# A change to a kernel

A Trainium2 kernel in raw Bass. Each change is traced through the code before it is run; then its result is given, and at the end why.

## The inputs

From the reference program:

~~~python
D_MODEL = 1024
BATCH = 1
SEQ = 256
DEPTH = 1
CHUNK = 64
N_META = 16
HEAD_DIM = 64
Q_BLOCK = 128
POOL_WINDOWS = (2, 4, 8, 16)
N_POOL_GROUPS = 4
POOL_WIDTH = D_MODEL // 4
POOL_GROUP = POOL_WIDTH // N_POOL_GROUPS
FOX_HEADS = (3 * D_MODEL // 8) // HEAD_DIM
FOX_WIDTH = FOX_HEADS * HEAD_DIM
SB_HEADS = (3 * D_MODEL // 8) // HEAD_DIM
SB_WIDTH = SB_HEADS * HEAD_DIM
MIX_WIDTH = POOL_WIDTH + FOX_WIDTH + SB_WIDTH
IN_WIDTH = POOL_WIDTH + 3 * FOX_WIDTH + FOX_HEADS + 3 * SB_WIDTH
IN_SPLITS = (
    POOL_WIDTH,
    POOL_WIDTH + FOX_WIDTH,
    POOL_WIDTH + 2 * FOX_WIDTH,
    POOL_WIDTH + 3 * FOX_WIDTH,
    POOL_WIDTH + 3 * FOX_WIDTH + FOX_HEADS,
    POOL_WIDTH + 3 * FOX_WIDTH + FOX_HEADS + SB_WIDTH,
    POOL_WIDTH + 3 * FOX_WIDTH + FOX_HEADS + 2 * SB_WIDTH,
)
D_FF = ((8 * D_MODEL // 3 + 255) // 256) * 256
EPS = 1e-6
DEPTH_2 = 2
D_FF_2 = 4 * D_MODEL
CONV_CH = D_MODEL // 2
CONV_WIDTH = 31
ATTN_HEAD_DIM = 64
MOBA_BLOCK = 256
def setup_inputs(seed=0):
    out = dict(first_inputs(seed))
    for name, value in second_inputs(seed + 1).items():
        if name != "x":
            out[name + "_2"] = value
    return out
def setup_inputs(seed=0):
    import zlib
    import numpy as np
    out = dict(_drawn_inputs(seed))
    spreads = {}
    factors = {'mix_norm_2': 2.914,
     'ab_ln_g_2': 13.902,
     'ab_ln_b_2': 29.233,
     'c_conv_b_2': 22.279,
     'c_b_r_2': 64.0,
     'c_b_i_2': 28.981,
     'mlp_norm_2': 5.035}
    for name, (base, spread) in spreads.items():
        noise = np.random.default_rng([zlib.crc32(name.encode()), seed]).standard_normal(out[name].shape)
        drawn = base * np.exp(spread * noise) if base else spread * noise
        out[name] = __import__('jax').numpy.asarray(drawn.astype(out[name].dtype))
    for name, factor in factors.items():
        out[name] = (out[name] * factor).astype(out[name].dtype)
    return out
~~~

## The kernel

This version passes the check below. Parts that the changes do not touch are left out, as marked.

~~~python
from contextlib import ExitStack
import concourse.bass as bass
from concourse import mybir
F32 = mybir.dt.float32
F32R = mybir.dt.float32r
ALU = mybir.AluOpType
ACT = mybir.ActivationFunctionType
AX = mybir.AxisListType.X
P = 128
DM = 1024
KC = DM // P
SEQ = 256
NMETA = 16
T1 = NMETA + SEQ
# ... lines 15 to 22 left out
CONV_T = 31
CONV_C = 4
SHIFTS = 4
CONV_Q = 8
CONV_X = SEQ + SHIFTS * (CONV_Q - 1)
LRU_T = 4
# ... lines 29 to 31 left out
R = 4
LOOKAHEAD = R - 1
FINAL_D = 5
FINAL_PAIRS = 3
WARM_UP = 16
PIECES = KC // 2
IN1 = 0
OUT1 = IN1 + 21
MLP1 = OUT1 + KC
IN2 = MLP1 + 3 * FF1
MLP2 = IN2 + 20 + KC
IN3 = MLP2 + 2 * FF2
OUT3 = IN3 + 16
MLP3 = OUT3 + KC
NSLABS = MLP3 + 2 * FF2
EARLY = tuple(n + i for n in (IN1, MLP1, IN2, MLP2, IN3, MLP3) for i in range(2)) + (IN2 - 1, IN3 - 1)
QF, KF, VF, PU, QS, KS, VS = 0, 3, 6, 9, 11, 14, 17
def in1_scale(d):
    return QSCALE if QF <= d < KF or QS <= d < KS else 1.0
def in1_lo(d):
    return NMETA if QF < d < KF or QS <= d < KS else 0
IN1_ORDER = (QF, KF, VF, QF + 1, KF + 1, VF + 1, QF + 2, KF + 2, VF + 2, PU, PU + 1, QS, KS, KS + 1, VS, QS + 1, KS + 2,
             VS + 1, VS + 2, QS + 2)
FOX_READY = 7
ROW1_SLOT = 14
SB_SCORES, SB_SUMS, SB_VALUES = {8: 0, 11: 1, 14: 2}, {10: 0, 13: 1, 16: 2}, {13: 0, 15: 1, 18: 2}
SB_LN, SB_SP, SB_HI, SB_W = SB_SCORES, {9: 0, 12: 1, 15: 2}, {9: 0, 12: 1, 15: 2}, {11: 0, 14: 1, 17: 2}
FOX_COPY, FOX_STAT, FOX_NORM = {7: 0, 11: 1, 15: 2}, {8: 0, 12: 1, 16: 2}, {10: 0, 13: 1, 17: 2}
# ... lines 60 to 65 stand in the diff
CONV_CHUNK = 3
CAT2_STEP = {12: 0, 13: 1, 15: 2, 16: 3, 17: 4}
OUT2_STEP = {13: 0, 14: 1, 16: 2, 17: 3, 18: 4}
OUT2_ORDER = (4, 5, 6, 0, 1, 2, 3, 7)
LN_MEAN_STEP, LN_VAR_STEP = 9, 10
IN3_ORDER = tuple(range(8, 16)) + tuple(range(8))
E_IN1 = 0
E_MLP1 = E_IN1 + 21
E_IN2 = E_MLP1 + 2 * FF1
E_MLP2 = E_IN2 + 20
E_IN3 = E_MLP2 + FF2
E_MLP3 = E_IN3 + 16
(ACC_OUT1, ACC_MLP1, ACC_OUT2, ACC_MLP2, ACC_OUT3, ACC_MLP3) = range(6)
(A_NORM1, A_MIX1, A_NORM2, A_MIX0, A_CAT2, A_MLP0, A_MIXC, A_LRU, A_MLPC) = range(9)
(F_MIX1, F_CAT2, F_CONV, F_LRU) = range(4)
(N_NORM1, N_NORM2, N_MIX0, N_MLP0, N_MIXC, N_MLPC, N_FINAL) = range(7)
RS0 = (0, 1, 2, 4, 5, 6, 7)
# ... lines 83 to 89 stand in the diff
GAIN = {N_NORM1: COL["norm1"], N_NORM2: COL["norm2"], N_MIX0: G_PROD, N_MLP0: COL["mlp_norm_2"],
        N_MIXC: COL["mix_norm_2"] + KC, N_MLPC: COL["mlp_norm_2"] + KC, N_FINAL: COL["final_norm_2"]}
SBQ = (0, 112, 240)
SBC = (0, 256, 400)
SBN = (256, 144, 16)
SBW = 416
FOX_S, MOBA_S = FOX_HEADS, MOBA_HEADS
FOX_U, MOBA_U = 2 * FOX_S, 2 * MOBA_S
FL_P = HD + FOX_HEADS
FOX_N = (NMETA + P, NMETA + SEQ)
FOX_TILES = ((P, NMETA), (P, P, NMETA))
MOBA_N = (P, 2 * P)
MOBA_TILES = ((P,), (P, P))
def build(nc, slabs, xT, par_in, fbias_in, poolw_in, gatew_in, convw_in, out):
    with ExitStack() as ctx:
        def sb(name, shape, dt=F32):
            return ctx.enter_context(nc.sbuf_tensor(name, shape, dt))
        def sem(name):
            return ctx.enter_context(nc.semaphore(name))
        bank = [ctx.enter_context(nc.psum_tensor(f"bank{i}", [P, 512], F32)) for i in range(8)]
        gemm_bank = bank[0:2]
        acc_bank = bank[2:6]
        stat_bank = bank[6]
        aux_bank = bank[7]
        def half(b, j):
            return b[:, SEQ * (j % 2):SEQ * (j % 2) + SEQ]
        def slot_bank(u):
            return acc_bank[3] if u % 2 else gemm_bank[0]
# ... lines 118 to 125 left out
        af = sb("af", [P, KC, SEQ])
# ... lines 127 to 133 left out
        r1 = sb("r1", [P, SEQ])
        proj = sb("proj", [P, 20, T1])
        hidhi = sb("hidhi", [P, 4, SEQ], F32R)
        hidlo = sb("hidlo", [P, 4, SEQ], F32R)
        tri_r = sb("tri_r", [P, P], F32R)
        ones_r = sb("ones_r", [P, P], F32R)
        par = sb("par", [P, PAR_N + KC])
# ... lines 141 to 147 left out
        dist = sb("dist", [P, 2, SEQ])
# ... lines 149 to 156 left out
        hidg = ssb[:, :, 0:SEQ]
        hidu = prob[:, 0:2, 0:SEQ]
        probT = sb("probT", [P, 2, 3 * P])
        y = sb("y", [P, KC, SEQ])
        hid, hid2 = y[:, 0:2, :], y[:, 2:4, :]
        zpad = sb("zpad", [P, CONV_C, CONV_X + SHIFTS])
        t8 = sb("t8", [P, KC, SEQ])
        cv = t8[:, 0:CONV_C, :]
        n_convw, n_zsh = CONV_C * 4 * CONV_Q * 32, CONV_C * 4 * CONV_X
        shared = sb("shared", [P, n_convw + n_zsh])
        convw = shared[:, 0:n_convw].rearrange("p (k g q m) -> p k g q m", k=CONV_C, g=4, q=CONV_Q)
        zsh = shared[:, n_convw:n_convw + n_zsh].rearrange("p (k g x) -> p k g x", k=CONV_C, g=4)
# ... lines 169 to 182 left out
        pd = first_only(P, 2, SEQ)
        sbz = [first_only(P, 2, SBW) for _ in range(2)]
        sbt, sbs = first_only(P, 2, SBW), first_only(P, 2, SBW)
        sbhi, sblo = (t[:, :, :].rearrange("p a b -> p (a b)")[:, 0:2 * SBW].rearrange("p (a b) -> p a b", a=2)
                      for t in (hidhi, hidlo))
        lam = sb("lam", [P, 4, KC])
        raw_loaded = [sem(f"raw_loaded{s}") for s in range(R)]
        piece_loaded = [[sem(f"piece_loaded{b}_{i}") for i in range(PIECES)] for b in range(2)]
        piece_hi, piece_lo = sem("piece_hi"), sem("piece_lo")
        hi_done, lo_done, slab_used = sem("hi_done"), sem("lo_done"), sem("slab_used")
        gemm_evac, acc_ready, prod_ready = sem("gemm_evac"), sem("acc_ready"), sem("prod_ready")
        x_loaded = [sem(f"x_loaded{i}") for i in range(KC // 2)]
        par_loaded, small_loaded = sem("par_loaded"), sem("small_loaded")
        consts, gprod = sem("consts"), sem("gprod")
        h_ready, h_final = sem("h_ready"), sem("h_final")
        sq_ready, sum_ready, stat_ready, rstd_ready = sem("sq_ready"), sem("sum_ready"), sem("stat_ready"), sem("rstd_ready")
        var2_ready = sem("var2_ready")
        af_ready, ahi_ready, alo_ready = sem("af_ready"), sem("ahi_ready"), sem("alo_ready")
        act_hid, hid_hi, hid_lo = sem("act_hid"), sem("hid_hi"), sem("hid_lo")
        fl_x, fl_ln, cum_ready, cum_t = sem("fl_x"), sem("fl_ln"), sem("cum_ready"), sem("cum_t")
        vT, v_ready = sem("vT"), sem("v_ready")
        s_ready, s_biased, m_ready, p_ready = sem("s_ready"), sem("s_biased"), sem("m_ready"), sem("p_ready")
        p_normed, pT, pT_copied, o_ready = sem("p_normed"), sem("pT"), sem("pT_copied"), sem("o_ready")
        o_copied = sem("o_copied")
        fox_T, fox_T_copied = sem("fox_T"), sem("fox_T_copied")
        z_ready, z_masked, z_ln, l_ready, r_ready = (sem("z_ready"), sem("z_masked"), sem("z_ln"), sem("l_ready"),
                                                     sem("r_ready"))
        sb_ones, sb_hi, sb_lo, sb_sq = sem("sb_ones"), sem("sb_hi"), sem("sb_lo"), sem("sb_sq")
        sb_stat, sb_std = sem("sb_stat"), sem("sb_std")
        r_masked, w_ready, sbo_ready, sbo_copied = sem("r_masked"), sem("w_ready"), sem("sbo_ready"), sem("sbo_copied")
        pool_d, pool_mixed = sem("pool_d"), sem("pool_mixed")
# ... lines 214 to 220 stand in the diff
        lam_ln, lam_ready, tap0 = sem("lam_ln"), sem("lam_ready"), sem("tap0")
        lru_sum, lru_gate, lru_exp, lru_aa, lru_m2 = sem("lru_sum"), sem("lru_gate"), sem("lru_exp"), sem("lru_aa"), sem("lru_m2")
        lru_root, lru_gelu, lru_ix, pad0 = sem("lru_root"), sem("lru_gelu"), sem("lru_ix"), sem("pad0")
        dve_chain, act_chain, pool_chain = sem("dve_chain"), sem("act_chain"), sem("pool_chain")
        scaled, fin_ready, stored = sem("scaled"), sem("fin_ready"), sem("stored")
        gatew = vtok[:, :, :].rearrange("p a b -> p (a b)")[:, 0:2 * DM].rearrange("p (g c t) -> p g c t", g=2, c=KC)
        flat = proj[:, :, :].rearrange("p c t -> p (c t)")
        sb_bank = (aux_bank, gemm_bank[1])
        sbo_bank = (half(gemm_bank[0], 0), half(gemm_bank[0], 1), half(aux_bank, 0))
        sbs_bank = (half(gemm_bank[0], 0), half(gemm_bank[0], 1), half(aux_bank, 1))
        consts_done = 13
        def hid_buf(f, last):
            return 2 if f == last else f % 2
        def row_operand(s, k):
            if s == A_LRU and k < 2:
                return hidhi[:, k, :], hidlo[:, k, :]
            return ahi[:, k, NMETA:], alo[:, k, NMETA:]
        block = ctx.enter_context(nc.Block())
        @block.sync
        def _(sp):
            sp.dma_start(h[:, 0:2, :], xT[:, 0:2, :]).then_inc(x_loaded[0], 16)
            for i in range(PIECES):
                for b in range(2):
                    sp.dma_start(raw[:, b, 2 * i:2 * i + 2, :], slabs[b][:, 2 * i:2 * i + 2, :]).then_inc(piece_loaded[b][i], 16)
            for s in range(2, R):
                sp.dma_start(raw[:, s, :, :], slabs[s]).then_inc(raw_loaded[s], 16)
            with sp.Fori(1, NSLABS // R) as it:
                for s in range(R):
# ... lines 249 to 258 left out
        def _(pool):
# ... lines 260 to 267 left out
            def pair_sums(i, lo=NMETA, n=KC // 2):
                for j in range(n):
                    pool.wait_ge(sq_ready, KC * i + 2 * j + 2)
                    a, b = sq[:, 2 * j, lo:], sq[:, 2 * j + 1, lo:]
                    pool.tensor_tensor(t8[:, j, :] if i == N_MIX0 else a, a, b, ALU.add).then_inc(sum_ready, 1)
# ... lines 273 to 282 left out
            step(pool.memset(block64[:, :], 0.0))
            step(pool.memset(block64[0:HD, 0:HD], 1.0))
            step(pool.memset(block64[HD:P, HD:P], 1.0))
            pool.memset(zero6[:, :], 0.0).then_inc(consts, 1)
            step(pool.memset(tri[:, :], 1.0))
            select(tri[:, :], ALU.is_ge, 0.0, 0, [[-1, P]], 1)
            step(pool.memset(fmask[:, :, :], 0.0))
            select(fmask[:, :, :], ALU.is_ge, -BIG, NMETA, [[P, 2], [-1, T1]], 1)
            step(pool.memset(sbneg[:, :], 0.0))
            for i in range(3):
                select(sbneg[:, SBC[i]:SBC[i] + SBN[i]], ALU.is_gt, -BIG, NMETA + SBQ[i] - P * i, [[1, SBN[i]]], -1)
            step(pool.iota(dist[:, :, :], pattern=[[P, 2], [-1, SEQ]], base=0, channel_multiplier=1,
                           allow_small_or_imprecise_dtypes=True))
            select(dist[:, :, :], ALU.is_ge, BIG, 0, [[P, 2], [-1, SEQ]], 1)
            step(pool.memset(zpad[:, :, CONV_T - 1 + SEQ:], 0.0))
            pool.memset(zpad[:, :, 0:CONV_T - 1], 0.0).then_inc(consts, 1)
            pool.wait_ge(gemm_evac, E_IN1 + 2 + IN1_ORDER.index(PU + 1))
            u_ = proj[:, PU:PU + 2, :]
            step(pool.tensor_tensor(win[:, :, 1:], u_[:, :, 1:], u_[:, :, 0:T1 - 1], ALU.add))
            step(pool.tensor_tensor(win2[:, :, 3:], win[:, :, 3:], win[:, :, 1:T1 - 2], ALU.add))
            step(pool.tensor_tensor(win[:, 1, 7:], win2[:, 1, 7:], win2[:, 1, 3:T1 - 4], ALU.add))
            pool.tensor_tensor(win2[:, 1, 15:], win[:, 1, 15:], win[:, 1, 7:T1 - 8], ALU.add).then_inc(pool_d, 1)
            pair_sums(N_NORM2)
            for k in range(CONV_C):
                pool.dma_start(convw[:, k, :, :, :], convw_in[:, k, :, :, :]).then_inc(convw_loaded, 16)
            pair_sums(N_MIX0)
            for i in range(CONV_C):
                k = GLU_ORDER[i]
# ... lines 311 to 316 stand in the diff
                        pool.dma_start(zsh[32 * s:32 * s + 32, k, g, :], zpad[32 * g:32 * g + 32, k, s:s + CONV_X])\
                            .then_inc(z_shifted[i], 16)
            pool.wait_ge(o_ready, FOX_S + MOBA_S)
            for g in range(2):
                pool.dma_start(gatew[:, g, :, :], gatew_in[g]).then_inc(gatew_loaded, 16)
            pair_sums(N_MLP0)
            pair_sums(N_MIXC)
            for j in range(KC):
                pool.wait_ge(lru_gate, 2 * j + 2)
                pool.tensor_tensor(y[:, j, :], y[:, j, :], af[:, j, :], ALU.mult).then_inc(lru_ix, 1)
            for j in range(KC):
                pool.wait_ge(lru_exp, j + 1)
                pool.tensor_tensor(sq[:, j, NMETA:], proj[:, 8 + j, NMETA:], proj[:, 8 + j, NMETA:], ALU.mult).then_inc(lru_aa, 1)
            pair_sums(N_MLPC)
            pair_sums(N_FINAL, n=FINAL_PAIRS)
        @block.scalar
        def _(act):
            chain = [0]
            def link(ins):
                chain[0] += 1
                ins.then_inc(act_chain, 1)
                act.wait_ge(act_chain, chain[0])
            act.dma_start(par[:, 0:PAR_N], par_in).then_inc(par_loaded, 16)
            for c in range(2, KC, 2):
                act.dma_start(h[:, c:c + 2, :], xT[:, c:c + 2, :]).then_inc(x_loaded[c // 2], 16)
            act.dma_start(fbias[:, :], fbias_in).then_inc(small_loaded, 16)
            act.dma_start(poolw[:, :, :], poolw_in).then_inc(small_loaded, 16)
            def split(n, q=0):
# ... lines 345 to 356 left out
            def residual_hi(i, lo=NMETA):
                for k in range(KC):
                    act.wait_ge(h_ready, KC * (i - 1) + k + 1)
                    if i < N_FINAL:
                        g = GAIN[i] + k
                        act.activation(ahi[:, k, lo:], h[:, k, lo:], ACT.Copy, scale=par[:, g:g + 1]).then_inc(ahi_ready, 1)
# ... lines 363 to 369 left out
            def inverse_root(dst, tmp, src, n, least=eps):
                link(act.activation(tmp, src, ACT.Ln, bias=least[:, 0:1], scale=1.0 / n))
# ... lines 372 to 382 left out
            def probabilities(s, s0, keys):
                for hd in range(2):
# ... lines 385 to 388 left out
                    elif s >= 2:
# ... lines 390 to 411 left out
            for i in range(PIECES):
                act.wait_ge(x_loaded[i], 16)
                for k in (2 * i, 2 * i + 1):
                    g = GAIN[N_NORM1] + k
                    act.activation(ahi[:, k, :], h[:, k, :], ACT.Copy, scale=par[:, g:g + 1]).then_inc(ahi_ready, 1)
# ... lines 417 to 425 left out
            for n in range(IN1, IN1 + FOX_READY + 1):
                split_ahead(n)
                if n == IN1 + 2:
                    act.wait_ge(fl_x, 1)
                    link(act.activation(lf[:, 1, :], lf[:, 0, :], ACT.Abs))
                    link(act.activation(lf[:, 2, :], lf[:, 1, :], ACT.Exp, scale=-1.0))
# ... lines 432 to 437 left out
            for u in range(ROW1_SLOT + KC):
# ... lines 439 to 443 left out
                elif u >= ROW1_SLOT:
# ... lines 445 to 486 left out
                if u in SB_LN:
# ... lines 488 to 491 left out
                    link(act.activation(sbt, sbz[p % 2], ACT.Abs))
                    link(act.activation(sbt, sbt, ACT.Exp, scale=-1.0))
# ... lines 494 to 499 left out
            norm_factor(N_NORM2, stat_bank[:, 0:SEQ])
# ... lines 501 to 524 left out
            inverse_root(rstd[:, NMETA:], std[:, NMETA:], std[:, NMETA:], DM, eps2).then_inc(rstd_ready, 1)
            act.wait_ge(rstd_ready, RS0[N_MIX0] + 1)
            inverse_root(r1[:, :], std[:, NMETA:], half(stat_bank, 0), DM).then_inc(rstd_ready, 1)
            for i in range(len(IN2_FIRST)):
                split_ahead(IN2 + i)
                if i in (1, 3, 5, 7):
                    k = GLU_ORDER[i // 2]
                    act.wait_ge(gemm_evac, E_IN2 + i + 1)
                    act.activation(sq[:, k, NMETA:], proj[:, 4 + k, NMETA:], ACT.Sigmoid).then_inc(glu, 1)
            exp_ln_tables()
            n = IN2 + len(IN2_FIRST)
            for u in range(MOBA_U + 3):
                if u in IN2_STEP or u in OUT2_STEP:
                    split_ahead(n)
                    n += 1
                if u == max(IN2_STEP) + 1:
                    act.wait_ge(slab_used, OUT2)
                    operand_hi(A_CAT2, F_CAT2, CAT2_STEP[u])
                if u % 2 == 0:
                    if 1 <= u // 2 <= MOBA_S:
                        transposed(u // 2 - 1, FOX_S, moba_copies)
                    if u % 4 == 0 and u < MOBA_U:
                        pair = u // 4
                        act.wait_ge(vT, 7 + pair)
                        act.activation(vtok[:, 0:2, P * pair:P * pair + P],
                                       acc_bank[2][:, 0:2 * P].rearrange("p (g d) -> p g d", g=2), ACT.Copy).then_inc(v_ready, 1)
                    if u // 2 < MOBA_S:
                        probabilities(u // 2, FOX_S, MOBA_N)
                if u >= 6 and u % 4 == 2:
# ... lines 554 to 562 stand in the diff
                        act.wait_ge(ln_dev, k + 1)
                        act.activation(sq[:, k, NMETA:], cv[:, k, :], ACT.Square).then_inc(ln_sq, 1)
                if u == LN_VAR_STEP:
                    act.wait_ge(ln_var, 1)
                    inverse_root(r1[:, :], std[:, NMETA:], half(acc_bank[3], 1), CONV_C * P).then_inc(ln_std, 1)
                if u == MOBA_U:
                    for k in range(CONV_C):
                        g, b = COL["ab_ln_g_2"] + k, COL["ab_ln_b_2"] + k
                        act.wait_ge(ln_norm, k + 1)
                        act.activation(af[:, CONV_CHUNK + k, :], cv[:, k, :], ACT.Silu, scale=par[:, g:g + 1], bias=par[:, b:b + 1])\
                            .then_inc(af_ready, 1)
                if u in CAT2_STEP and u > max(IN2_STEP) + 1:
                    operand_hi(A_CAT2, F_CAT2, CAT2_STEP[u])
            for i in range(max(CAT2_STEP.values()) + 1, KC):
                operand_hi(A_CAT2, F_CAT2, i)
                split_ahead(OUT2 + i)
            exp_ln_tables()
            link(act.activation(lam[:, 0, :], par[:, COL["c_lambda_2"]:COL["c_lambda_2"] + KC], ACT.Abs))
            link(act.activation(lam[:, 1, :], lam[:, 0, :], ACT.Exp, scale=-1.0))
            act.activation(lam[:, 2, :], lam[:, 1, :], ACT.Ln, bias=1.0).then_inc(lam_ln, 1)
            residual_hi(N_MLP0)
            squares()
            split_early(MLP2)
            norm_factor(N_MLP0, stat_bank[:, 0:SEQ])
            def squared_relu(f, n, e0, q=0, row=True):
                split_ahead(n, q)
                act.wait_ge(gemm_evac, e0 + f + 1 + 2 * q)
                if f == 2:
# ... lines 591 to 609 left out
            norm_factor(N_MIXC, stat_bank[:, 0:SEQ])
            def gates(k):
                act.wait_ge(lru_sum, k + 1)
                for g, (dst, name) in enumerate(((sq[:, k, NMETA:], "c_b_r_2"), (y[:, k, :], "c_b_i_2"))):
                    b = COL[name] + k
                    act.activation(dst, half(acc_bank[k % 4], g), ACT.Sigmoid, bias=par[:, b:b + 1]).then_inc(lru_gate, 1)
# ... lines 616 to 622 left out
            for i in range(2 * KC):
                if IN3 + i < OUT3 - 1:
                    split_ahead(IN3 + i)
                if i < KC:
                    w, b = COL["c_conv_w_2"] + KC * (LRU_T - 1) + i, COL["c_conv_b_2"] + i
                    act.wait_ge(gemm_evac, E_IN3 + i + 1)
                    act.activation(af[:, i, :], proj[:, 8 + i, NMETA:], ACT.Identity, scale=par[:, w:w + 1],
                                   bias=par[:, b:b + 1]).then_inc(tap0, 1)
# ... lines 631 to 655 left out
            norm_factor(N_MLPC, stat_bank[:, 0:SEQ])
            squared_relu_mlp(MLP3, E_MLP3)
            residual_hi(N_FINAL)
            for k in range(FINAL_D, KC):
                g = GAIN[N_FINAL] + k
                act.activation(af[:, k, :], h[:, k, NMETA:], ACT.Copy, scale=par[:, g:g + 1]).then_inc(scaled, 1)
            norm_factor(N_FINAL, stat_bank[:, 0:SEQ])
        @block.vector
        def _(dve):
            chain = [0]
            def link(ins):
                chain[0] += 1
                ins.then_inc(dve_chain, 1)
                dve.wait_ge(dve_chain, chain[0])
# ... lines 670 to 685 left out
            def residual_lo(i, s, k, lo=NMETA):
                g = GAIN[i] + k
                dve.wait_ge(ahi_ready, KC * s + k + 1)
                dve.scalar_tensor_tensor(alo[:, k, lo:], h[:, k, lo:], par[:, g:g + 1], ahi[:, k, lo:].bitcast(F32),
                                         ALU.mult, ALU.subtract).then_inc(alo_ready, 1)
            def acc_add(m, n, i, s):
                for j in range(KC):
# ... lines 693 to 696 left out
                    dve.tensor_tensor(h[:, j, NMETA:], half(acc_bank[j // 2], j), h[:, j, NMETA:], ALU.add)\
# ... lines 698 to 701 left out
            def take(n, src, d, scale=1.0, lo=NMETA, ahead=True):
                dve.wait_ge(slab_used, n + 1)
                dve.scalar_tensor_tensor(proj[:, d, lo:], src[:, lo:T1], scale, rstd[:, lo:],
                                         ALU.mult, ALU.mult).then_inc(gemm_evac, 1)
# ... lines 706 to 718 left out
            def normalized(s, s0, keys):
                n, u = keys[s % 2], 2 * s
                dve.wait_ge(p_ready, 2 * (s0 + s) + 2)
                link(dve.reciprocal(rinv[:, u:u + 2], rsum[:, u:u + 2]))
                for hd in range(2):
                    pr = prob[:, 2 * (s % 2) + hd, 0:n]
                    dve.tensor_scalar(pr, pr, rinv[:, u + hd:u + hd + 1], None, ALU.mult).then_inc(p_normed, 1)
# ... lines 726 to 732 left out
            g0, g1 = COL["final_norm"], COL["mix_norm_2"]
            dve.tensor_tensor(par[:, G_PROD:G_PROD + KC], par[:, g0:g0 + KC], par[:, g1:g1 + KC], ALU.mult).then_inc(gprod, 1)
            link(dve.tensor_tensor(gg[:, :], par[:, g0:g0 + KC], par[:, g0:g0 + KC], ALU.mult))
# ... lines 736 to 751 left out
            dve.tensor_tensor(lf[:, 4, :], gemm_bank[0][0:FL_P, 0:T1], rstd[0:FL_P, :], ALU.mult).then_inc(gemm_evac, 1)
            dve.wait_ge(gemm_evac, E_IN1 + 1)
            dve.tensor_scalar(lf[:, 0, :], lf[:, 4, :], fbias[:, 0:1], None, ALU.add).then_inc(fl_x, 1)
            split_ahead(IN1)
            for n in range(IN1 + 1, IN1 + FOX_READY + 1):
                d = IN1_ORDER[n - IN1 - 1]
                take(n, in1_bank(n - IN1), d, in1_scale(d), in1_lo(d))
                if n == IN1 + 5:
                    dve.wait_ge(fl_ln, 1)
                    link(dve.scalar_tensor_tensor(lf[:, 1, :], lf[:, 0, :], 0.0, lf[:, 3, :], ALU.min, ALU.subtract))
                    dve.wait_ge(consts, consts_done)
                    dve.tensor_tensor_scan(cum[:, :], lf[:, 1, :], zero6[:, :], 0.0, ALU.add, ALU.add).then_inc(cum_ready, 1)
                if n in (IN1 + 6, IN1 + 7):
                    for k in range(4 * (n - IN1 - 6), 4 * (n - IN1 - 5)):
                        dve.tensor_scalar(gmat[:, k, :], ones[:, :], gg[:, k:k + 1], None, ALU.mult).then_inc(gprod, 1)
            def fox_bias(s, hd, dst):
                t, n = s % 2, FOX_N[s % 2]
                c = FOX_HEADS * t + 2 * (s // 2) + hd
                return dve.scalar_tensor_tensor(dst, acc_bank[hd][:, 0:n], cumT[:, c:c + 1], fmask[:, t, 0:n],
                                                ALU.add, ALU.add)
            dve.wait_ge(cum_t, 1)
            dve.tensor_scalar(cumT[:, :], aux_bank[:, 0:2 * FOX_HEADS], 1.0, None, ALU.mult).then_inc(cum_t, 1)
            dve.wait_ge(cum_t, 2)
            def head_norm(k):
                g = COL["fox_out_gain"] + k
                dve.scalar_tensor_tensor(af[:, 2 + k, :], y[:, 2 + k, :], par[:, g:g + 1], sq[:, k, NMETA:],
                                         ALU.mult, ALU.mult).then_inc(af_ready, 1)
            for u in range(ROW1_SLOT + KC):
# ... lines 780 to 789 left out
                if u in SB_SCORES:
# ... lines 791 to 794 left out
                    for hd in range(2):
                        ins = dve.tensor_tensor(sbz[p % 2][:, hd, :], sb_bank[hd][:, 0:SBW], sbneg[:, :], ALU.add)
                    ins.then_inc(z_masked, 1)
                if u in SB_SP:
# ... lines 799 to 802 left out
                    dve.scalar_tensor_tensor(sbs, sbz[p % 2], 0.0, sbt, ALU.max, ALU.add).then_inc(l_ready, 1)
# ... lines 804 to 809 left out
                if u == 7:
                    dve.wait_ge(pool_mixed, 1)
                    for c in range(2):
                        g = COL["pool_scale"] + c
                        dve.tensor_scalar(af[:, c, :], half(aux_bank, c), par[:, g:g + 1], None, ALU.mult).then_inc(af_ready, 1)
# ... lines 815 to 823 left out
                if u == 6:
                    dve.wait_ge(pool_d, 1)
                    for w, buf, p0, c in ((2, win, 0, 0), (4, win2, HD, 0), (8, win, 0, 1), (16, win2, HD, 1)):
                        ins = dve.scalar_tensor_tensor(pd[p0:p0 + HD, c, :], buf[p0:p0 + HD, c, NMETA:], 1.0 / w,
                                                       proj[p0:p0 + HD, PU + c, NMETA:], ALU.mult, ALU.subtract)
# ... lines 829 to 837 left out
            def swiglu(f, n, q=0, row=True):
                dve.wait_ge(slab_used, n + 1 + 12 * q)
                src = aux_bank if f == 1 else gemm_bank[0]
                dve.tensor_tensor(hidg[:, f % 2, :], src[:, NMETA:T1], rstd[:, NMETA:], ALU.mult).then_inc(gemm_evac, 1)
                split_ahead(n, 3 * q)
                dve.wait_ge(slab_used, n + 2 + 12 * q)
                dve.tensor_tensor(hidu[:, f % 2, :], gemm_bank[1][:, NMETA:T1], rstd[:, NMETA:], ALU.mult).then_inc(gemm_evac, 1)
                dve.wait_ge(gemm_evac, E_MLP1 + 2 * f + 2 + 8 * q)
                dve.wait_ge(act_hid, f + 1 + 4 * q)
                dve.tensor_tensor(hid2[:, f % 2, :], hidu[:, f % 2, :], hid[:, f % 2, :], ALU.mult).then_inc(prod_ready, 1)
                dve.wait_ge(hid_hi, f + 1 + 4 * q)
                b = hid_buf(f, FF1 - 1)
                dve.tensor_tensor(hidlo[:, b, :], hid2[:, f % 2, :], hidhi[:, b, :].bitcast(F32),
                                  ALU.subtract).then_inc(hid_lo, 1)
                split_ahead(n + 1, 3 * q)
                if f >= 1 and row:
                    split_ahead(n + 2, 3 * q)
            swiglu(0, MLP1)
            swiglu(1, MLP1 + 2)
            with dve.Fori(0, (FF1 - 6) // 4) as it:
                for j in range(4):
                    swiglu(2 + j, MLP1 + 5 + 3 * j, it)
            swiglu(FF1 - 4, IN2 - 13)
            swiglu(FF1 - 3, IN2 - 10)
            swiglu(FF1 - 2, IN2 - 7, row=False)
            swiglu(FF1 - 1, IN2 - 5)
            split_ahead(IN2 - 2)
            acc_add(ACC_MLP1, IN2 - 1, N_MIX0, A_MIX0)
            split_early(IN2)
            dve.wait_ge(stat_ready, N_MIX0 + 1)
            link(dve.tensor_scalar(std[:, NMETA:], half(stat_bank, 0), EPS, None, ALU.mult))
            dve.tensor_tensor(std[:, NMETA:], half(stat_bank, 1), std[:, NMETA:], ALU.add).then_inc(var2_ready, 1)
            dve.wait_ge(rstd_ready, RS0[N_MIX0] + 1)
            def final_residual(k):
                if k == 0:
                    dve.wait_ge(rstd_ready, RS0[N_MIX0] + 2)
# ... lines 874 to 881 stand in the diff
            def alibi_bias(s, hd, dst):
                t, n = s % 2, MOBA_N[s % 2]
                slope = 2.0 ** (-8.0 * (2 * (s // 2) + hd + 1) / MOBA_HEADS)
                return dve.scalar_tensor_tensor(dst, dist[:, t, 0:n], -slope, gemm_bank[hd][:, 0:n],
                                                ALU.mult, ALU.add)
            n = IN2 + len(IN2_FIRST)
            for u in range(MOBA_U + 3):
                if u == max(IN2_STEP) + 1:
                    operand_lo(A_CAT2, CAT2_STEP[u])
                    split_ahead(OUT2 - 1)
                softmax_slot(u, MOBA_S, FOX_S, MOBA_N, alibi_bias)
                if u == LN_VAR_STEP + 1:
                    dve.wait_ge(ln_std, 1)
                    for k in range(CONV_C):
                        dve.tensor_tensor(cv[:, k, :], cv[:, k, :], r1[:, :], ALU.mult).then_inc(ln_norm, 1)
                if u in IN2_STEP:
                    c = IN2_STEP[u]
                    take(n, acc_bank[n % 2], c, QSCALE if 8 <= c < 12 else 1.0, ahead=n < OUT2 - 1)
                    n += 1
                if u in OUT2_STEP:
                    split_ahead(n)
# ... lines 903 to 910 stand in the diff
            for i in range(max(CAT2_STEP.values()) + 1, KC):
                operand_lo(A_CAT2, i)
                split_ahead(OUT2 + i)
            acc_add(ACC_OUT2, MLP2 - 1, N_MLP0, A_MLP0)
            split_early(MLP2)
            dve.wait_ge(rstd_ready, RS0[N_MLP0] + 1)
            def squared_relu(f, n, e0, m0, q=0, row=True):
                dve.wait_ge(slab_used, n + 1 + 4 * q)
                dve.scalar_tensor_tensor(hid[:, f % 2, :], col_bank(f)[:, NMETA:T1], 0.0, rstd[:, NMETA:],
                                         ALU.max, ALU.mult).then_inc(gemm_evac, 1)
                split_ahead(n, q)
                dve.wait_ge(gemm_evac, e0 + f + 1 + 2 * q)
                dve.tensor_tensor(hid2[:, f % 2, :], hid[:, f % 2, :], hid[:, f % 2, :], ALU.mult).then_inc(prod_ready, 1)
                dve.wait_ge(prod_ready, m0 + f + 1 + 2 * q)
                dve.wait_ge(hid_hi, m0 + f + 1 + 2 * q)
                b = hid_buf(f, FF2 - 1)
                dve.tensor_tensor(hidlo[:, b, :], hid2[:, f % 2, :], hidhi[:, b, :].bitcast(F32),
                                  ALU.subtract).then_inc(hid_lo, 1)
                if f >= 2 and row:
                    split_ahead(n + 1, q)
            def squared_relu_mlp(base, e0, m0):
                for f in range(3):
                    squared_relu(f, base + f, e0, m0)
                split_ahead(base + 4)
                with dve.Fori(0, (FF2 - 5) // 2) as it:
                    for j in range(2):
                        squared_relu(3 + j, base + 5 + 2 * j, e0, m0, it)
                squared_relu(FF2 - 3, base + 2 * FF2 - 7, e0, m0)
# ... lines 939 to 942 left out
            link(dve.memset(proj[:, 8:16, NMETA - LRU_T + 1:NMETA], 0.0))
            dve.wait_ge(lam_ln, 1)
            c = COL["c_lambda_2"]
            link(dve.tensor_scalar(lam[:, 0, :], par[:, c:c + KC], -1.0, 0.0, ALU.mult, ALU.max))
            link(dve.tensor_tensor(lam[:, 1, :], lam[:, 0, :], lam[:, 2, :], ALU.add))
            dve.tensor_scalar(lam[:, 3, :], lam[:, 1, :], -LRU_C, None, ALU.mult).then_inc(lam_ready, 1)
# ... lines 949 to 951 left out
            def decay_steps(js):
                for j in js:
                    dve.wait_ge(lru_aa, j + 1)
                    dve.scalar_tensor_tensor(sq[:, j, NMETA:], sq[:, j, NMETA:], 1.0, t8[:, j, :], ALU.add, ALU.mult)\
                       .then_inc(lru_m2, 1)
            def recur(j):
                dve.wait_ge(lru_root, j + 1)
                dve.wait_ge(lru_ix, j + 1)
                link(dve.tensor_tensor(y[:, j, :], y[:, j, :], sq[:, j, NMETA:], ALU.mult))
                link(dve.tensor_tensor_scan(t8[:, j, :], proj[:, 8 + j, NMETA:], y[:, j, :], 0.0, ALU.mult, ALU.add))
            for i, c in enumerate(IN3_ORDER):
# ... lines 963 to 966 left out
                if 1 <= i <= KC:
                    k = i - 1
                    dve.wait_ge(tap0, k + 1)
                    for t in range(LRU_T - 1):
                        w = COL["c_conv_w_2"] + KC * t + k
                        x0 = NMETA - LRU_T + 1 + t
                        ins = dve.scalar_tensor_tensor(af[:, k, :], proj[:, 8 + k, x0:x0 + SEQ], par[:, w:w + 1],
                                                       af[:, k, :], ALU.mult, ALU.add)
                        if t < LRU_T - 2:
                            link(ins)
# ... lines 977 to 981 left out
            def gated_output(j):
                dve.wait_ge(lru_gelu, j + 1)
                dve.tensor_tensor(af[:, j, :], t8[:, j, :], proj[:, j, NMETA:], ALU.mult).then_inc(af_ready, 1)
# ... lines 985 to 999 left out
            for k in range(FINAL_D):
                g = GAIN[N_FINAL] + k
                ins = dve.tensor_scalar(af[:, k, :], h[:, k, NMETA:], par[:, g:g + 1], None, ALU.mult)
            link(ins)
            dve.wait_ge(rstd_ready, RS0[N_FINAL] + 1)
            dve.wait_ge(scaled, KC - FINAL_D)
            for k in range(0, KC, 2):
                dve.tensor_tensor(y[:, k:k + 2, :], af[:, k:k + 2, :],
                                  rstd[:, NMETA:].rearrange("p (a t) -> p a t", a=1).broadcast_to((P, 2, SEQ)),
                                  ALU.mult).then_inc(fin_ready, 1)
        @block.tensor
        def _(pe):
# ... lines 1012 to 1153 left out
            def fox_values(s):
# ... lines 1155 to 1160 left out
                elif pair >= 1:
# ... lines 1162 to 1189 left out
            def sb_values(p):
# ... lines 1191 to 1193 left out
                for j in range(3):
                    m = P if j < 2 else NMETA
                    for hd in range(2):
                        b = HD * hd
                        ins = pe.matmul(sbo_bank[p][b:b + HD, SBQ[j]:SEQ], vtok[0:m, j, FOX_W + P * p + b:FOX_W + P * p + b + HD],
# ... lines 1199 to 1201 left out
            for u in range(ROW1_SLOT + KC):
# ... lines 1203 to 1215 left out
                if u == 7:
# ... lines 1217 to 1219 left out
                    for g in range(4):
                        b, c = HD * (g % 2), g // 2
                        ins = pe.matmul(aux_bank[b:b + HD, SEQ * c:SEQ * c + SEQ], poolw[b:b + HD, c, :],
# ... lines 1223 to 1270 left out
            first_columns(MLP1, A_NORM2)
            stats(N_NORM2)
            gate_up(1, MLP1 + 2)
            hidden_row(0, MLP1 + 4, 0, first=True)
            with pe.Fori(0, (FF1 - 6) // 4) as it:
                for j in range(4):
                    gate_up(2 + j, MLP1 + 5 + 3 * j, it)
                    hidden_row(1 + j, MLP1 + 7 + 3 * j, it * 4 + 1 + j, it * 3)
            gate_up(FF1 - 4, IN2 - 13)
            hidden_row(FF1 - 5, IN2 - 11, FF1 - 5)
            gate_up(FF1 - 3, IN2 - 10)
            hidden_row(FF1 - 4, IN2 - 8, FF1 - 4)
            gate_up(FF1 - 2, IN2 - 7)
            gate_up(FF1 - 1, IN2 - 5)
            hidden_row(FF1 - 3, IN2 - 3, FF1 - 3)
            last_rows(FF1 - 2, IN2 - 2, FF1 - 2)
            first_columns(IN2, A_MIX0)
            stats(N_MIX0)
            for i in range(2, len(IN2_FIRST)):
                if i > 2:
                    pe.wait_ge(gemm_evac, E_IN2 + i - 1)
                column(IN2 + i, col_bank(i))
            n, taken = IN2 + len(IN2_FIRST), E_IN2 + len(IN2_FIRST)
            def moba_bank(pair):
                pe.wait_ge(v_ready, 7 + pair)
                if pair >= 1:
                    pe.wait_ge(af_ready, KC * F_CAT2 + pair)
            def conv_half(i, part):
                k = GLU_ORDER[i]
# ... lines 1300 to 1307 stand in the diff
                                        zsh[:, k, g, SHIFTS * q:SHIFTS * q + SEQ], start=(q == 0), stop=(q == CONV_Q - 1),
                                        skip_group_check=True)
                if part == 1:
                    ins.then_inc(conv_summed, 1)
            for u in range(MOBA_U + 3):
                new_pair = u % 4 == 0 and u < MOBA_U
                if new_pair:
                    pe.wait_ge(gemm_evac, taken - (1 if u else 0))
                s = u // 2
                if u % 2 == 0:
                    if s < MOBA_S:
                        pair_scores(s, FOX_S, 8, 12, NMETA, MOBA_N, gemm_bank)
                    if 1 <= s <= MOBA_S:
                        pair_transposes(s - 1, FOX_S, MOBA_TILES, lambda hd, j: stat_bank[:, SEQ * hd + P * j:SEQ * hd + P * j + P])
                elif 1 <= s <= MOBA_S:
                    pe.wait_ge(pT_copied, s)
                    if s % 2:
                        moba_bank(s // 2)
                    pair_values(s - 1, MOBA_TILES, aux_bank)
                if new_pair:
                    pe.wait_ge(gemm_evac, taken)
                    for g in range(2):
                        ins = pe.transpose(acc_bank[2][:, P * g:P * g + P],
                                           proj[:, 16 + u // 4, NMETA + P * g:NMETA + P * g + P], ident[:, :])
                    ins.then_inc(vT, 1)
                if u in IN2_STEP:
                    pe.wait_ge(gemm_evac, taken - 1)
                    column(n, acc_bank[n % 2])
                    n, taken = n + 1, taken + 1
                if u in OUT2_STEP:
                    if OUT2_STEP[u] == 0:
# ... lines 1339 to 1348 stand in the diff
                if u == LN_VAR_STEP:
                    pe.wait_ge(ln_sq, CONV_C)
                    for k in range(CONV_C):
                        ins = pe.matmul(half(acc_bank[3], 1), ones[:, :], sq[:, k, NMETA:], start=(k == 0),
                                        stop=(k == CONV_C - 1))
                    ins.then_inc(ln_var, 1)
            for i in range(max(OUT2_STEP.values()) + 1, KC):
                operand_row(OUT2, A_CAT2, i)
            def squared_relu_mlp(base, e0, m0, s, i):
                first_columns(base, s)
                stats(i)
                column(base + 2, col_bank(2))
                hidden_row(0, base + 3, m0, first=True)
                hidden_row(1, base + 4, m0 + 1)
                def column_and_row(f, n, q=0):
                    pe.wait_ge(gemm_evac, q * 2 + (e0 + f - 1))
                    column(n, gemm_bank[f % 2], q)
                    hidden_row(f - 1, n + 1, q * 2 + (m0 + f - 1), q)
                with pe.Fori(0, (FF2 - 5) // 2) as it:
                    for j in range(2):
                        column_and_row(3 + j, base + 5 + 2 * j, it)
                column_and_row(FF2 - 3, base + 2 * FF2 - 7)
                for f in (FF2 - 2, FF2 - 1):
                    pe.wait_ge(gemm_evac, e0 + f - 1)
                    column(base + FF2 - 3 + f, gemm_bank[f % 2])
                hidden_row(FF2 - 3, base + 2 * FF2 - 3, m0 + FF2 - 3)
                last_rows(FF2 - 2, base + 2 * FF2 - 2, m0 + FF2 - 2)
            squared_relu_mlp(MLP2, E_MLP2, FF1, A_MLP0, N_MLP0)
# ... lines 1377 to 1397 left out
def lay_out(a, np):
# ... lines 1399 to 1435 left out
    convw = np.zeros((SHIFTS, 32, CONV_C, 4, CONV_Q, 32), np.float32)
    for t in range(CONV_T):
        for c in range(32):
            convw[t % SHIFTS, c, :, :, t // SHIFTS, c] = a["ab_conv_w_2"][0, t].reshape(CONV_C, 4, 32)[:, :, c]
    return {
        "slabs": np.stack(s).reshape(NSLABS, P, KC, P),
        "xT": np.ascontiguousarray(x.T.reshape(KC, P, T1).transpose(1, 0, 2)),
        "par": np.ascontiguousarray(np.concatenate([a[name].reshape(-1, P) for name, _ in PAR]).T),
# ... lines 1444 to 1446 left out
        "convw": convw.reshape(P, CONV_C, 4, CONV_Q, 32),
    }
def kernel(**inputs):
# ... lines 1450 to 1455 left out
    out = nc.dram_tensor("out", (P, KC, SEQ), F32, kind="ExternalOutput").ap()
    build(nc, *args, out)
    r = run(nc, [arrays], core_ids=[0])
    return np.ascontiguousarray(r.results[0]["out"].transpose(2, 1, 0)).reshape(1, SEQ, DM)
~~~

## The check

Each version is built for the chip and then run in the instruction-level simulator with its race detector on. The run must end, and the outputs must be finite and agree with the reference within bounds. A version can fail by a data race, a semaphore race, a deadlock, NaN or inf, wrong values, a read of memory that it has not written, or a refusal by the build. The simulator fills memory that was never written with NaN and refuses most reads of bytes that still belong to an earlier tile.

## Change 1, to the kernel above

~~~diff
--- before.py
+++ after.py
@@ -60,6 +60,7 @@
 SB_COPY, SB_STAT, SB_NORM = {14: 0, 16: 1, 18: 2}, {15: 0, 17: 1, 19: 2}, {17: 0, 19: 1, 20: 2}
 IN2_FIRST = (0, 4, 2, 6, 1, 5, 3, 7, 8, 12, 16)
 GLU_ORDER = (0, 2, 1, 3)
+TAPS_COLUMN, TAPS_SLOT = {6: 2, 7: 2, 8: 2, 9: 2, 10: 2}, (3, 3, 3, 3, 3, 2, 2, 2)
 IN2_STEP = {1: 9, 2: 13, 3: 17, 4: 10, 6: 14, 7: 18, 8: 11, 10: 15, 11: 19}
 OUT2 = IN2 + 20
 PAIR_CHUNK = (0, 1, 2, 7)
@@ -83,7 +84,7 @@
 PAR = (("norm1", KC), ("norm2", KC), ("final_norm", KC), ("mix_norm_2", 2 * KC), ("mlp_norm_2", 2 * KC),
        ("final_norm_2", KC), ("c_conv_b_2", KC), ("c_b_r_2", KC), ("c_b_i_2", KC), ("c_lambda_2", KC),
        ("pool_scale", 2), ("fox_out_gain", 3), ("sb_out_gain", 3), ("ab_ln_g_2", CONV_C), ("ab_ln_b_2", CONV_C),
-       ("c_conv_w_2", LRU_T * KC))
+       ("c_conv_w_2", LRU_T * KC), ("ab_conv_w_2", CONV_T * CONV_C))
 COL = {name: sum(n for _, n in PAR[:i]) for i, (name, _) in enumerate(PAR)}
 PAR_N = sum(n for _, n in PAR)
 G_PROD = PAR_N
@@ -214,7 +215,7 @@
         hsq, hstat, hstd = sem("hsq"), sem("hstat"), sem("hstd")
         glu, z_pad, convw_loaded = sem("glu"), sem("z_pad"), sem("convw_loaded")
         z_shifted = [sem(f"z_shifted{i}") for i in range(CONV_C)]
-        conv_summed, conv = sem("conv_summed"), sem("conv")
+        conv_summed, conv, conv_taps = sem("conv_summed"), sem("conv"), sem("conv_taps")
         ln_mean, ln_dev, ln_sq, ln_var = sem("ln_mean"), sem("ln_dev"), sem("ln_sq"), sem("ln_var")
         ln_std, ln_norm = sem("ln_std"), sem("ln_norm")
         gatew_loaded = sem("gatew_loaded")
@@ -311,6 +312,8 @@
                 pool.wait_ge(glu, i + 1)
                 pool.tensor_tensor(zpad[:, k, CONV_T - 1:CONV_T - 1 + SEQ], proj[:, k, NMETA:], sq[:, k, NMETA:], ALU.mult)\
                     .then_inc(z_pad, 1)
+                if i == 0:
+                    continue
                 pool.wait_ge(z_pad, i + 1)
                 for s in range(SHIFTS):
                     for g in range(4):
@@ -554,9 +557,9 @@
                     pair = u // 4 - 1
                     act.wait_ge(o_ready, FOX_S + 2 * pair + 2)
                     act.activation(af[:, PAIR_CHUNK[pair], :], aux_bank[:, 0:SEQ], ACT.Copy).then_inc(af_ready, 1)
-                if 2 <= u <= 2 * CONV_C and u % 2 == 0:
-                    i = u // 2 - 1
-                    act.wait_ge(conv_summed, i + 1)
+                if 2 <= u <= 2 * CONV_C - 2 and u % 2 == 0:
+                    i = u // 2
+                    act.wait_ge(conv_summed, i)
                     act.activation(cv[:, GLU_ORDER[i], :], half(acc_bank[3], i), ACT.Copy).then_inc(conv, 1)
                 if u == LN_MEAN_STEP:
                     for k in range(CONV_C):
@@ -874,8 +877,25 @@
                 g = COL["final_norm"] + k
                 dve.scalar_tensor_tensor(h[:, k, NMETA:], h[:, k, NMETA:], par[:, g:g + 1], r1[:, :],
                                          ALU.mult, ALU.mult).then_inc(h_final, 1)
+            def taps(t0, n):
+                k = GLU_ORDER[0]
+                if n and t0 == 0:
+                    dve.wait_ge(z_pad, 1)
+                for t in range(t0, t0 + n):
+                    w = COL["ab_conv_w_2"] + CONV_C * t + k
+                    z = zpad[:, k, t:t + SEQ]
+                    if t == 0:
+                        link(dve.tensor_scalar(cv[:, k, :], z, par[:, w:w + 1], None, ALU.mult))
+                    elif t < CONV_T - 1:
+                        link(dve.scalar_tensor_tensor(cv[:, k, :], z, par[:, w:w + 1], cv[:, k, :], ALU.mult, ALU.add))
+                    else:
+                        dve.scalar_tensor_tensor(cv[:, k, :], z, par[:, w:w + 1], cv[:, k, :], ALU.mult, ALU.add)\
+                           .then_inc(conv_taps, 1)
+                return t0 + n
+            tap = 0
             for i, c in enumerate(IN2_FIRST):
                 take(IN2 + i, col_bank(i), c, QSCALE if 8 <= c < 12 else 1.0)
+                tap = taps(tap, TAPS_COLUMN.get(i, 0))
                 if i < 4:
                     final_residual(2 * i)
                     final_residual(2 * i + 1)
@@ -903,8 +923,11 @@
                     n += 1
                 if u in CAT2_STEP and u > max(IN2_STEP) + 1:
                     operand_lo(A_CAT2, CAT2_STEP[u])
+                if u < len(TAPS_SLOT):
+                    tap = taps(tap, TAPS_SLOT[u])
                 if u == LN_MEAN_STEP:
                     dve.wait_ge(ln_mean, 1)
+                    dve.wait_ge(conv_taps, 1)
                     for k in range(CONV_C):
                         dve.scalar_tensor_tensor(cv[:, k, :], half(acc_bank[3], 0), -1.0 / (CONV_C * P), cv[:, k, :],
                                                  ALU.mult, ALU.add).then_inc(ln_dev, 1)
@@ -1300,8 +1323,8 @@
                 if part == 0:
                     pe.wait_ge(convw_loaded, 16 * CONV_C)
                     pe.wait_ge(z_shifted[i], 16 * 4 * SHIFTS)
-                    if i >= 1:
-                        pe.wait_ge(conv, i)
+                    if i >= 2:
+                        pe.wait_ge(conv, i - 1)
                 for q in range(part * CONV_Q // 2, (part + 1) * CONV_Q // 2):
                     for g in range(4):
                         ins = pe.matmul(half(acc_bank[3], i)[32 * g:32 * g + 32, :], convw[:, k, g, q, :],
@@ -1339,10 +1362,11 @@
                         pe.wait_ge(v_ready, 10)
                     operand_row(OUT2, A_CAT2, OUT2_STEP[u])
                     n += 1
-                if 1 <= u <= 2 * CONV_C:
-                    conv_half((u - 1) // 2, (u - 1) % 2)
+                if 1 <= u <= 2 * CONV_C - 2:
+                    conv_half((u + 1) // 2, (u - 1) % 2)
                 if u == LN_MEAN_STEP:
-                    pe.wait_ge(conv, CONV_C)
+                    pe.wait_ge(conv, CONV_C - 1)
+                    pe.wait_ge(conv_taps, 1)
                     for k in range(CONV_C):
                         ins = pe.matmul(half(acc_bank[3], 0), ones[:, :], cv[:, k, :], start=(k == 0), stop=(k == CONV_C - 1))
                     ins.then_inc(ln_mean, 1)
~~~

### Trace

Step 1. Hunks in order.
- `TAPS_COLUMN`, `TAPS_SLOT`: two host-side schedules.
- `PAR`: 31*4 = 124 new columns for `ab_conv_w_2`; `PAR_N`, `G_PROD` and `par` grow.
- New semaphore `conv_taps`.
- Pool: `continue` at i == 0 drops 16 DMAs into `zsh[:, 0]` and all increments of `z_shifted[0]`.
- ACT: copies from `acc_bank[3]` become i = 1, 2, 3 at u = 2, 4, 6, waiting `conv_summed` 1, 2, 3.
- DVE: `taps` writes `cv[:, 0, :]` from `zpad[:, 0]` and `par`; called in the IN2 column loop and in slots u = 0..7; a wait on `conv_taps` at slot 9.
- PE: `conv_half` runs for i = 1..3 over u = 1..6; its waits on `conv` shift by one; the mean waits `conv` 3 and `conv_taps` 1.

Step 2. Do the host columns hold the weights under the index used? `par` is built by `a[name].reshape(-1, P)` and transposed. The existing `convw` code reads `a["ab_conv_w_2"][0, t].reshape(CONV_C, 4, 32)`, so each tap has 512 channels. The leading dimension appears to be 1, as `ab_ln_g_2` takes only `CONV_C` columns. Row t*4 + k then holds channels 128k..128k+127 of tap t, which is `COL["ab_conv_w_2"] + CONV_C * t + k`. The DMA `par[:, 0:PAR_N]` and `G_PROD = PAR_N` follow the new total. The array's shape is not printed, so this rests on that inference.

Step 3. Is the arithmetic the same convolution? On PE, partition 32s + c of `zsh` holds `zpad[32g + c, k, s + x]`, and the moving slice starts at 4q. With t = s + 4q the product is weight t times `zpad[..., t + x]`. The new code uses `zpad[:, k, t:t + SEQ]`, the same window. At t = 30 it ends at 286, inside the 288 columns. Channel 128k + p sits on partition p in both forms.

Step 4. Are there exactly 31 taps? Columns i = 6..10 give 10, so t = 0..9. Slots give 3*5 + 2*3 = 21, so t = 10..30. For i = 0..5 the call is `taps(0, 0)`: no wait and no instruction. At i = 6 t = 0 uses `tensor_scalar`, writing `cv[:, 0]` without reading it. In slot 3 t runs 19..21. In slot 7 t = 29 is linked and t = 30 takes the `else` branch and increments `conv_taps` once.

Step 5. Each tap reads what the previous tap wrote on the same engine. The Trainium skill's Vector engine page warns that the drain does not make this safe without a semaphore. Every tap but the last is wrapped in `link`, which increments `dve_chain` and waits for the count. The last tap's reader on PE waits `conv_taps`, and DVE's own reader waits it again. The `chain` counter is advanced by every link in program order, and no link stands in the printed body of `swiglu`.

Step 6. Who writes `zpad[:, 0]` before the read? Columns 30..285 come from the Pool multiply that increments `z_pad`; `dve.wait_ge(z_pad, 1)` precedes t = 0. That semaphore has no other incrementer printed, and i = 0 is first, with k = `GLU_ORDER[0]` = 0. The zero columns 0..29 and 286.. come from Pool memsets, the first tail one held by `step`, the last incrementing `consts`. DVE waited `consts` for `consts_done` earlier; part of that count is in lines left out. Is there another order for columns 0..29? The memset and the multiply of `zpad` give core k the same 16 partitions, so each core writes its memset share before its multiply share, and the multiply's completion covers all eight cores. No later printed write hits `zpad[:, 0]`.

Step 7. `cv` is `t8[:, 0:4]`, and `pair_sums(N_MIX0)` writes `t8[:, 0..3]` for PE statistics. Could tap 0 overwrite them too early? DVE passes `dve.wait_ge(stat_ready, N_MIX0 + 1)` before the column loop, and then reads both halves of `stat_bank`, which the statistics produce. The body of `stats` is left out; what is printed puts the statistics before the wait. The Pool writes are also earlier than `z_pad` 1 on Pool's queue. Between i = 6 and slot 9 the printed writers of `t8` are ACT into indices 2, 1, 3 and the taps into 0: disjoint.

Step 8. Can DVE at i = 6 block the engine it waits for? `z_pad` 1 needs `glu` 1, issued by ACT at i = 1 after `gemm_evac` reaches E_IN2 + 2, which DVE's take at i = 1 gave. Pool reaches that point after `pair_sums(N_MIX0)`, whose results were already consumed. Thus nothing in this wait depends on DVE's column 6 or later.

Step 9. PE trips. u = 1: i = 1 part 0; u = 2: i = (2+1)//2 = 1 part 1; u = 3, 4: i = 2; u = 5, 6: i = 3. Each increments `conv_summed` at part 1, giving 1, 2, 3. The waits on `z_shifted[1..3]` for 256 still have their 16 DMAs of 16 each. No wait on `z_shifted[0]` remains in the printed code. `zsh[:, 0]` is never written now; is it read? k is 2, 1, 3 only.

Step 10. Bank `acc_bank[3]`. i = 1 goes to half 1, i = 2 to half 0, i = 3 to half 1. For i = 1 no `conv` wait is needed; at u = 0 PE waited `gemm_evac` for `taken`, which DVE reaches only after its `acc_add` reads of this bank. For i = 2 PE waits `conv` 1, the finished ACT copy of i = 1; for i = 3, `conv` 2. PE writes and ACT reads of the bank therefore alternate. The start flag clears bits over the whole bank per quadrant, per the Trainium skill's PSUM page, but no group is open in the other half then. The mean into half 0 waits `conv` 3, so the last copy has ended.

Step 11. ACT trips: u = 2 copies i = 1 to `cv[:, 2]`, u = 4 i = 2 to `cv[:, 1]`, u = 6 i = 3 to `cv[:, 3]`. With the taps on `cv[:, 0]`, all four chunks are written before the mean. DVE's subtraction reads ACT's chunks after `ln_mean`, which PE gives only after `conv` 3.

Step 12. Orders that ran through the removed DMA path: ACT's square writes `sq[:, 0]`, which Pool read for the gate at i = 0. Is that still ordered? Pool's `z_pad` 1 goes to DVE, then `ln_dev`, and ACT waits `ln_dev`. The chain holds. A later overwrite of `proj[:, 0]` by DVE follows its own `z_pad` wait.

Step 13. Slot deadlock: DVE gives `conv_taps` at the end of slot 7; PE asks at slot 9 after its other slot work. DVE's slots up to 7 need nothing that PE issues after this wait. DVE at slot 9 waits only afterwards.

Step 14. Operand legality: `tensor_scalar` and `scalar_tensor_tensor` with fp32 SBUF tensors and a `[P, 1]` pointer scalar, all starting at partition 0, so the two-quadrant hang does not apply. `par` grows 496 bytes per partition; the total cannot be formed from the printed lines.

Step 15. No fault followed from the printed lines. The riskiest new access is tap 0 writing `t8[:, 0]` over the pair sums, closed by `dve.wait_ge(stat_ready, N_MIX0 + 1)`; next is the `zpad` read, closed by `dve.wait_ge(z_pad, 1)`. The residual doubt is SBUF space and the left-out helper bodies. The forecast is that the version passes.

Verdict before the run: it passes the check (chance of passing: 87 in 100).

### Result

The version passed the check. It also gave the right result on a Trainium2 chip.

## Why change 1 passed

A near version deadlocked:

~~~text
DeadlockException: Deadlock detected!
simulate(): machine quiescent with 8 timeline(s) still parked — deadlock:
  Core 0: DVE waits for PL, PL waits for ACT, ACT waits for DVE.
  The program has branches, so an instruction said to be still to come may never run.
  Core 0: DVE is stuck at I-2208 (EventSemaphore, just before kernel.py:878): z_pad (Sem179) is 0 and must be >= 1. PL I-213 (TensorTensor, kernel.py:313) would add 1, but PL is stuck at it; 3 more instructions would add to it.
[cut]
~~~

From that version to this one:

~~~diff
--- before.py
+++ after.py
@@ -880,5 +880,5 @@
             def taps(t0, n):
                 k = GLU_ORDER[0]
-                if t0 == 0:
+                if n and t0 == 0:
                     dve.wait_ge(z_pad, 1)
                 for t in range(t0, t0 + n):
~~~

The easiest place to break is the wait inside `taps`. The column loop calls `taps(tap, TAPS_COLUMN.get(i, 0))` for every i, and for i = 0..5 that is `taps(0, 0)`. The line `if n and t0 == 0:` makes those six calls issue nothing, so DVE first waits for `z_pad` at i = 6.

By then DVE's take at i = 1 has raised `gemm_evac` to E_IN2 + 2. That is what ACT awaits at i = 1 before the Sigmoid that increments `glu`; Pool waits for `glu` 1 before the multiply that increments `z_pad`.

The near version has `if t0 == 0:`. Its call at i = 0 waits for `z_pad` after only the take of column 0, so the take of column 1 stands behind the wait. The message shows that cycle: DVE waits for Pool, Pool for ACT, ACT for DVE, with `z_pad` 0 and Pool's I-213 TensorTensor stuck. The part of it shown does not name the semaphores of the last two links; by the code they are likely `glu` and `gemm_evac`.

The deciding rule comes from the code: an engine must not wait for a value that depends on an instruction later in its own stream.

The trace in hindsight. The forecast was right. Steps 4 and 8 decided it: step 4 found that `taps(0, 0)` issues "no wait and no instruction" for i = 0..5, and step 8 followed `z_pad` back through `glu` to the take at i = 1. Neither said what an unguarded wait at i = 0 would do, and step 15 ranked the `t8` overwrite and the `zpad` read as riskiest instead. The pass settles the weight layout inferred in step 2 and the space left open in step 14, and shows no fault from the left-out bodies of `stats` and the first `consts` steps on which steps 6 and 7 partly rested. The chip result was right too.

To carry over. When a helper that begins with a wait is called from every trip of a loop, check the trips where it has no work: the wait must not be issued before the instruction, in the same engine's stream, on which the awaited increment depends.
